# A change to a kernel

A Trainium2 kernel in raw Bass. Each change is traced through the code before it is run; then its result is given, and at the end why.

## The inputs

From the reference program:

~~~python
D_MODEL = 1024
BATCH = 1
SEQ = 128
DEPTH = 2
DEC_BATCH = 1
DEC_SEQ = 256
PAST_LEN = 128
F32 = jnp.float32
NEG = -1e30
GRID_W = 64
HEAD_DIM = 64
SCALE = HEAD_DIM ** -0.5
ROPE_BASE = 10000.0
EPS = 1e-6
HG_HEADS = 4
HG_DK = 64
HG_DV = 64
HG_W = HG_HEADS * HG_DK
HG_CHUNK = 16
WIN_HEADS = 6
WIN_KV = 2
WIN = 128
POOL_GROUPS = 4
POOL_GC = 64
POOL_W = POOL_GROUPS * POOL_GC
POOL_SIZES = (2, 4, 8, 16)
NA_HEADS = 4
NA_KH = 8
NA_KW = 16
NA_QW = 16
NA_SPAN = NA_QW + NA_KW
QBLK = 128
N_BRANCH = 4
BRANCH_W = (HG_W, WIN_HEADS * HEAD_DIM, POOL_W, NA_HEADS * HEAD_DIM)
MIX_W = sum(BRANCH_W)
IN_SIZES = (HG_W, HG_W, HG_W, HG_W, HG_W,
            WIN_HEADS * HEAD_DIM, WIN_KV * HEAD_DIM, WIN_KV * HEAD_DIM,
            POOL_W,
            NA_HEADS * HEAD_DIM, NA_HEADS * HEAD_DIM, NA_HEADS * HEAD_DIM)
IN_COLS = sum(IN_SIZES)
N_EXPERTS = 32
TOP_K = 4
D_EXPERT = 256
D_SHARED = 256
ROUTED_SCALE = 2.5
MOE_BLK = 128
~~~

The reference program's inputs, by name, type and shape:

~~~text
x_prompt: float32 [1, 128, 1024]
x_sample: float32 [1, 256, 1024]
cache_win_k: float32 [1, 2, 128, 2, 64]
cache_win_v: float32 [1, 2, 128, 2, 64]
cache_na_k: float32 [1, 2, 128, 4, 64]
cache_na_v: float32 [1, 2, 128, 4, 64]
state_hgrn: float32 [1, 2, 2, 4, 64, 64]
c: float32 [1, 1024]
c_ctx: float32 [1024]
w_mod: float32 [2, 1024, 6144]
b_mod: float32 [2, 6144]
norm1_g: float32 [2, 1024]
norm2_g: float32 [2, 1024]
w_in: float32 [2, 1024, 2944]
w_mgate: float32 [2, 1024, 4096]
b_mgate: float32 [2, 4096]
hg_lb: float32 [2, 2, 256]
hg_onorm: float32 [2, 64]
win_qn: float32 [2, 64]
win_kn: float32 [2, 64]
win_sink: float32 [2, 6]
pool_w: float32 [2, 4, 64, 64]
pool_scale: float32 [2, 256]
na_qn: float32 [2, 64]
na_kn: float32 [2, 64]
na_rpb: float32 [2, 4, 15, 31]
w_branch: float32 [2, 1152, 1024]
w_out: float32 [2, 1024, 1024]
w_router: float32 [2, 1024, 32]
b_router: float32 [2, 32]
w_eg: float32 [2, 32, 1024, 256]
w_eu: float32 [2, 32, 1024, 256]
w_ed: float32 [2, 32, 256, 1024]
w_sg: float32 [2, 1024, 256]
w_su: float32 [2, 1024, 256]
w_sd: float32 [2, 256, 1024]
~~~

## The kernel

This version passes the check below. Parts that the changes do not touch are left out, as marked.

~~~python
import concourse.bass as bass
from concourse import mybir
from contextlib import ExitStack
import itertools
F32 = mybir.dt.float32
ALU = mybir.AluOpType
ACT = mybir.ActivationFunctionType
AX = mybir.AxisListType
P = 128
D = 1024
KC = D // P
T = 384
# ... lines 13 to 28 left out
DSLOT = 2 * D
HB = P // 2
# ... lines 31 to 33 left out
NBANK = 4
# ... lines 35 to 53 left out
CNA = CN["ident"][0]
class Cursor:
    def __init__(self, order):
        self.order, self.at = order, 0
    def next(self):
        i = self.order[self.at]
        self.at = (self.at + 1) % len(self.order)
        return i
    def restart(self, order=None):
        self.at = 0
        if order is not None:
# ... lines 65 to 71 stand in the diff
    for q, kind in enumerate(PAIR_KINDS):
        if kind == "f":
            jobs.append((full, (2 * q, 2 * q + 1)))
            unit_of[full] = 2 * q
            full += 1
        else:
            for h in range(2):
                jobs.append((half, (2 * q + h,)))
                unit_of[half] = 2 * q + h
                half += 1
    assert full == FULL - 1 and half == NE
    unit_of[FULL - 1] = 2 * len(PAIR_KINDS)
    return jobs, unit_of
JOBS, UNIT_OF = expert_plan()
NPAIR = len(PAIR_KINDS)
NSTAT = 2 * NPAIR
NU = NSTAT + 2 * (1 + EXTRA)
NUX = NU + 2
LOOP_PAIR = 9
DEEP = 5
# ... lines 92 to 99 stand in the diff
    return (1 + x + (x >= LOOP_JOB)) % 4
def loop_slot(l):
    return JOB_SLOTS[l][LOOP_JOB % NSLOT]
LOOP_DOWN = (1 + LOOP_JOB) % 4
def head_place(i):
    if i < 6:
        g = i // 3
        return i % 3, 3, 0, 64 * g, 768 + 64 * g, 64 * g, 2 + i // 2, 64 * (i % 2)
    h = i - 6
    return 4 + h // 2, 6 + h // 2, 1 + h // 2, 64 * (h % 2), 1408 + 64 * h, 128 + 64 * h, 7 + h // 2, 64 * (h % 2)
# ... lines 110 to 119 left out
def attention_fill(l):
# ... lines 121 to 123 left out
    for part in plan:
        step = []
        for x in part:
            step.append(("mod", i) if x == "m" else ("unit", int(x, 16)))
            i += x == "m"
        steps.append(step)
    assert i == len(ATT_MODS[l])
    return steps
def slot_plan():
    free, slots, jobs = list(range(NSLOT)), [], []
    for l in range(DEPTH):
        order, held = [], {}
        def take(name):
            held[name] = free.pop(0)
            order.append(held[name])
        def give(name):
            free.append(held.pop(name))
# ... lines 141 to 163 left out
        slots.append(order)
        jobs.append(free + [held["shared"]])
# ... lines 166 to 182 left out
def build(nc, A, O):
    ctx = ExitStack()
    with ctx:
        def sb(name, shape):
            return ctx.enter_context(nc.sbuf_tensor(name, shape, F32))
        def sem(name):
            return ctx.enter_context(nc.semaphore(name))
# ... lines 190 to 230 left out
        def ib(name, shape, dt):
            return ctx.enter_context(nc.sbuf_tensor(name, shape, dt))
# ... lines 233 to 248 left out
        h2_d = nc.dram_tensor("h2_rows", [T, D], F32, kind="Internal").ap()
        sum_d = [nc.dram_tensor(f"expert_sums{b}", [2 * T, D // 2], F32, kind="Internal").ap() for b in range(2)]
# ... lines 251 to 300 left out
        aT = [ar(P), ar(P)]
        hN = ar(NT, D)
        XG = [ar(D), ar(D)] + [hN[:, t, :] for t in range(NT)]
        XT = [ar(KC, P), ar(KC, P)]
        Y = [ar(D // 2), ar(D // 2)]
        dslot_arena = ar(DSLOT)
        logits = sq[:, 0, :]
        rank_tiles = XT[0].rearrange("p a b -> p (a b)")[0:NE, :]
        above, at_rank, rank_unit = (rank_tiles[:, NE * k:NE * k + NE] for k in range(3))
        rank_rows = rank_tiles[:, 3 * NE:5 * NE]
        key_of, rank_of, cap_of, unit_of_rank = (small[0:NE, 56 + k:57 + k] for k in range(4))
        warmed = small[:, 62:63]
        merged_flat = merged[:, :, :].rearrange("p a b -> p (a b)")
# ... lines 314 to 319 stand in the diff
        nat_flat = nat[:, :, :].rearrange("p a b -> p (a b)")
        dslots = [nat_flat[:, 0:DSLOT], nat_flat[:, DSLOT:2 * DSLOT], dslot_arena,
                  hT[:, :, :].rearrange("p a b -> p (a b)")[:, 0:DSLOT]]
        acc_flat = yT[:, 0:8, :].rearrange("p a b -> p (a b)")
        acc = acc_flat.rearrange("p (t n) -> p t n", n=D)
        acc_second = merged_flat.rearrange("p (t n) -> p t n", n=D)
        acc_now = [sum_d[b].rearrange("(k t p) n -> t p k n", k=2, p=P) for b in range(2)]
        Ylast = XG[(NPAIR - 1 - DEEP + 1) % DEEP].rearrange("p (k n) -> p k n", k=2)
        last_hot = gb[0]
        last_token = small[:, 60:61]
        Ysh = acc_flat.rearrange("p (t n) -> p t n", n=D // 2)
        vb = [ctx.enter_context(nc.psum_tensor(f"vb{i}", [P, 512], F32)) for i in range(NBANK)]
        ab = [ctx.enter_context(nc.psum_tensor(f"ab{i}", [P, 512], F32)) for i in range(NBANK)]
# ... lines 333 to 337 left out
        vfull = [sem(f"vfull{i}") for i in range(NBANK)]
        vfree = [sem(f"vfree{i}") for i in range(NBANK)]
        afull = [sem(f"afull{i}") for i in range(NBANK)]
        afree = [sem(f"afree{i}") for i in range(NBANK)]
# ... lines 342 to 389 left out
        exp_wanted = sem("exp_wanted")
        exp_ready = sem("exp_ready")
        p_ready = sem("p_ready")
        pt_ready = sem("pt_ready")
        s_free = sem("s_free")
        ya_ready = sem("y_from_scalar_ready")
        gb_ready = sem("gb_ready")
        gb_free = sem("gb_free")
        merged_ready = sem("merged_ready")
        sc_ready = sem("sc_ready")
        hid_full = [sem("hid_full0"), sem("hid_full1")]
        si_ready = sem("si_ready")
        a_ready = sem("a_ready")
        at_ready = sem("at_ready")
        acc_ready = sem("acc_ready")
        chosen_ready = sem("chosen_ready")
        logits_ready = sem("logits_evacuated")
        rank_hot_ready, rank_rows_ready = sem("ranks_one_hot_ready"), sem("units_and_capacities_ready")
        h2_stored = sem("h2_stored")
        entries_ready = sem("entries_ready")
        tables_full = sem("unit_tables_full")
        experts_ranked = sem("experts_ranked")
        jobs_sp, jobs_pool, jobs_pe, jobs_act = (sem(f"job_count_ready_{e}") for e in ("sp", "pool", "pe", "act"))
        dloaded = [sem(f"down_slot_loaded{i}") for i in range(4)]
        dfreed = [sem(f"down_slot_freed{i}") for i in range(4)]
        attention_done = sem("attention_read_out")
# ... lines 416 to 421 left out
        shared_full = [sem(f"shared_rows_full{i}") for i in range(2)]
        shared_ready = sem("shared_ready")
        shared_stored = sem("shared_stored")
        rows_out = [sem(f"rows_gathered{i}") for i in range(DEEP)]
# ... lines 426 to 439 left out
        def head_scales(eng, ops, k):
# ... lines 441 to 445 left out
            eng.drain()
# ... lines 447 to 454 left out
        def _(sp):
            cur = Cursor(SLOTS[0])
            def load(parts, s=None):
                s = cur.next() if s is None else s
# ... lines 459 to 465 left out
            for l in range(DEPTH):
# ... lines 467 to 483 left out
                def branch_and_gate(p, u):
                    two, nb = PASSES[p], u // 4
                    if u % 8 == 0:
                        def rows(s):
                            at, parts = 0, []
                            for b in two:
                                y0, n = BRANCH_CHUNKS[b][0], len(BRANCH_CHUNKS[b])
                                parts.append((s[:, 512 * at:512 * (at + n)].rearrange("p (c n) -> p c n", c=n),
# ... lines 492 to 496 left out
                    load(lambda s: [(s[:, 2048 * k:2048 * (k + 1)].rearrange("p (c n) -> p c n", c=KC),
                                     layer("w_mgate").rearrange("(p c) n -> p c n", c=KC)[
                                         :, :, D * b + 256 * nb:D * b + 256 * nb + 256])
# ... lines 500 to 511 left out
                for kind, x in itertools.chain(*attention_fill(l)):
                    if kind == "mod":
                        mods([ATT_MODS[l][x]])
                    elif x % 4 == 0:
# ... lines 516 to 527 left out
                def load_down(i, src):
                    sp.wait_ge(dfreed[i], 1).then_inc(dfreed[i], -1)
# ... lines 530 to 552 left out
        def _(pool):
# ... lines 554 to 564 left out
            for l in range(DEPTH):
# ... lines 566 to 572 left out
                def window(dst, src, h, edge):
                    n = PADU - edge + 1
                    nc.gpsimd.tensor_tensor(dst[..., edge:n], src[..., edge - h:n - h], src[..., edge + h:n + h], ALU.add)
                    pool.drain()
                def mean(g, s):
                    q = slice(64 * (g % 2), 64 * (g % 2) + 64)
                    nc.gpsimd.tensor_tensor(s[q, lo:hi], s[q, lo:hi], inv[q, g // 2, lo:hi], ALU.mult)
                    pool.drain()
                    nc.gpsimd.tensor_tensor(u[q, g // 2, lo:hi], s[q, lo:hi], u[q, g // 2, lo:hi], ALU.subtract)
                    pool.drain()
                nc.gpsimd.tensor_tensor(s2[:, :, 1:PADU], u[:, :, 0:PADU - 1], u[:, :, 1:PADU], ALU.add)
                pool.drain()
# ... lines 585 to 587 left out
                s8, s16 = s2[:, 0, :], s2[:, 1, :]
                window(s8, s4[:, 1, :], 2, 4)
                window(s16, s8, 4, 8)
                mean(2, s8)
                mean(3, s16)
                pool.drain().then_inc(pooled_ready, 1)
                pool.wait_ge(head_roots_ready, 1).then_inc(head_roots_ready, -1)
                head_scales(pool, nc.gpsimd, 1)
                pool.drain().then_inc(na_ready_pe, 1)
                pool.sem_inc(na_ready_act, 1)
                for n in range(SHARED // 2):
                    pool.wait_ge(ups_ready, 1).then_inc(ups_ready, -1)
                    nc.gpsimd.tensor_tensor(aa[n % 2], si[n % 2], ups[n % 2], ALU.mult)
                    pool.drain().then_inc(a_ready, 1)
                for b in range(2):
                    nc.gpsimd.memset(XG[b], 0.0)
                pool.drain()
                pool.wait_ge(h2_stored, 16).then_inc(h2_stored, -16)
                pool.wait_ge(table_ready, 1).then_inc(table_ready, -1)
                for q in range(DEEP):
                    gather(row_index[:, q:q + 1], q, rows_out[q])
                pool.wait_ge(shared_stored, 32).then_inc(shared_stored, -32)
                pool.wait_ge(sums_zeroed, 16).then_inc(sums_zeroed, -16)
                for u in range(NSTAT - 2):
                    if u == 2 * (LOOP_PAIR - 2):
                        pool.wait_ge(jobs_pool, 1).then_inc(jobs_pool, -1)
                        nc.gpsimd.tensor_copy(row_now[:, :], row_index[:, NPAIR:NPAIR + 1])
                        nc.gpsimd.tensor_copy(sum_now[:, :], sum_index[:, NSTAT:NSTAT + 2])
                        pool.drain()
# ... lines 617 to 620 left out
                    if u == 2 * LOOP_PAIR:
                        with pool.Fori(0, job_rounds(pool)) as j:
                            for b in range(2):
                                add(sum_now[:, b:b + 1], b, late_sums_out)
                            pool.drain().then_inc(yj_free[0], 1)
# ... lines 626 to 628 left out
                            pool.drain()
                            pool.wait_ge(late_rows_read, 1).then_inc(late_rows_read, -1)
                            gather_late(late_rows_out)
                            pool.drain().then_inc(late_rows_in[l], 1)
# ... lines 633 to 644 left out
        def _(pe):
            v, a, sl = Cursor(range(NBANK)), Cursor(range(NBANK)), Cursor(SLOTS[0])
            release = []
            def mm(out, lhsT, rhs, start, stop, last=False):
                i = nc.tensor.matmul(out, lhsT, rhs, start=start, stop=stop, skip_group_check=True)
                if release and not last:
                    i.then_inc(release.pop(0), 1)
                return i
            def group(ring, body):
                b = ring.next()
                banks, full, free = (vb, vfull, vfree) if ring is v else (ab, afull, afree)
                pe.wait_ge(free[b], 1).then_inc(free[b], -1)
                last = body(banks[b])
                last.then_inc(full[b], 1)
            def slot():
                s = sl.next()
                if freed[s] in release:
# ... lines 662 to 664 left out
            def flush():
                while release:
                    pe.drain().then_inc(release.pop(0), 1)
            def run(out, pairs, chunks=False):
                for k, (x, y) in enumerate(pairs):
                    if chunks:
                        pe.wait_ge(h_ready, 1).then_inc(h_ready, -1)
                    last = mm(out, x, y, k == 0, k == len(pairs) - 1, k == len(pairs) - 1)
# ... lines 673 to 677 left out
            def mean_square():
                def squares(o):
                    for c in range(KC):
                        pe.wait_ge(sq_ready, 1).then_inc(sq_ready, -1)
                        last = mm(o[:, 0:T], c_("ones"), sq[:, c, :], c == 0, c == KC - 1, c == KC - 1)
                    return last
                group(a, squares)
            def wview(w, c=KC):
                return w[:, 0:c * (SLOT // c)].rearrange("p (c n) -> p c n", c=c)
            def up(b, x, w):
                pe.wait_ge(vfree[b], 1).then_inc(vfree[b], -1)
                wu = w[:, :].rearrange("p (c k n) -> p c k n", c=KC, k=2)
                for c in range(KC):
                    for k in range(2):
                        last = mm(vb[b][HB * k:HB * k + HB, 0:2 * P], x(c), wu[:, c, k, :], c == 0, c == KC - 1, c == KC - 1)
                last.then_inc(hid_full[b], 1)
# ... lines 694 to 705 stand in the diff
                x = XL if b is None else XG[b]
                group(a, lambda o: trans(o, [x[:, P * c:P * c + P] for c in range(4 * g, 4 * g + 4)]))
            for i in range(4):
                pe.sem_inc(dfreed[i], 1)
            for s in range(NSLOT):
                pe.sem_inc(freed[s], 1)
            pe.wait_ge(silu_c_ready, 1).then_inc(silu_c_ready, -1)
            for l in range(DEPTH):
                v.restart(), a.restart()
                def mod_block():
                    s, w = slot()
                    def block(o):
                        for c in range(KC):
                            q = 32 * (c % 4)
                            last = mm(o[q:q + 32, :], scT[:, c, :], wview(w)[:, c, :], c < 4, c >= 4, c == KC - 1)
                        return last
                    group(a, block)
                    release.append(freed[s])
                def mod_turned(rows=mod_rows):
                    pe.wait_ge(mod_rows_ready, 1).then_inc(mod_rows_ready, -1)
                    def fold(o):
                        for n in range(4):
                            last = mm(o[:, 2 * n:2 * n + 2], rows[:, P * n:P * n + P], c_("fold")[:, 0:2], True, True, True)
# ... lines 729 to 731 left out
                def project(i):
# ... lines 733 to 746 left out
                    if i + 1 == len(GROUPS) or GROUPS[i + 1][0] != b:
                        release.append(freed[s])
# ... lines 749 to 761 left out
                for r in range(2):
# ... lines 763 to 770 left out
                    for t in ((0, 1, 2), (0, 2, 1))[r]:
                        pe.wait_ge(vx_ready, 1).then_inc(vx_ready, -1)
                        for pr in range(2):
                            def ds(o):
                                for h2 in range(2):
                                    h = 2 * pr + h2
                                    last = mm(o[64 * h2:64 * h2 + 64, :], kdN[:, t, 64 * h:64 * h + 64], VX[:, h, :],
# ... lines 778 to 782 left out
                    def pair_of_banks():
                        banks = [v.next(), v.next()]
                        for b in banks:
                            pe.wait_ge(vfree[b], 1).then_inc(vfree[b], -1)
                        return banks
                    for t in range(NT):
                        banks = pair_of_banks()
                        for pr in range(2):
                            for h2 in range(2):
                                last = mm(vb[banks[h2]][:, P * pr:P * pr + P], KE[64 * h2:64 * h2 + 64, pr, P * t:P * t + P],
                                          QE[64 * h2:64 * h2 + 64, pr, P * t:P * t + P], True, True, True)
                                if pr == 1:
                                    last.then_inc(vfull[banks[h2]], 1)
                    for t in range(NT):
                        pe.wait_ge(att_ready, 1).then_inc(att_ready, -1)
                        banks = pair_of_banks()
                        for pr in range(2):
                            for h2 in range(2):
                                h = 2 * pr + h2
                                mm(vb[banks[h2]][:, P * pr:P * pr + P].rearrange("p (a b) -> p a b", b=HD), attS[t][:, h, :],
                                   nat[:, t, HD * h:HD * h + HD].unsqueeze(1).to_broadcast([P, 2, HD]), pr == 0, False)
                        for pr in range(2):
                            for g in range(4):
                                row = TC * t + 2 * g + (t > 0) + r
                                for h2 in range(2):
                                    q = slice(64 * h2, 64 * h2 + 64)
                                    last = mm(vb[banks[h2]][32 * g:32 * g + 32, P * pr:P * pr + P],
                                              QX[q, pr, P * t + 32 * g:P * t + 32 * g + 32],
                                              S[q, pr, row:row + 2, :].rearrange("p a b -> p (a b)"), False, True, True)
                                    if pr == 1 and g == 3:
                                        last.then_inc(vfull[banks[h2]], 1)
                pe.wait_ge(pooled_ready, 1).then_inc(pooled_ready, -1)
                for k in range(2):
                    def pmap(o):
                        for h2 in range(2):
                            q = slice(64 * h2, 64 * h2 + 64)
                            mm(o[q, 0:P], poolw[q, k, :], uT[q, k, 8:8 + P], True, True)
                            last = mm(o[q, P:T], poolw[q, k, :], uT[q, k, 152:152 + 256], True, True)
# ... lines 821 to 823 left out
                def gate_of(two, u):
# ... lines 825 to 831 left out
                    if u % 4 == 3:
                        release.append(freed[held["gate"][0]])
                def branch_of(two, u):
# ... lines 835 to 841 left out
                    if u % 8 == 7:
                        release.append(freed[held["branch"][0]])
# ... lines 844 to 865 left out
                def scores(j):
                    at = [head_place(i)[:4] for i in PAIRS[j]]
                    for t in range(NT):
                        banks = [v.next(), v.next()]
                        for b in banks:
                            pe.wait_ge(vfree[b], 1).then_inc(vfree[b], -1)
                        for part in range(1 if t == 0 else 2):
                            for b, (qc, kc, cc, p0) in zip(banks, at):
# ... lines 874 to 876 left out
                                last = mm(vb[b][:, n0:n1], qkT[q, qc, P * t:P * t + P], keys, True, True, True)
                                if part == (t > 0):
                                    last.then_inc(vfull[b], 1)
# ... lines 880 to 895 left out
                for j, pair in enumerate(PAIRS):
# ... lines 897 to 904 left out
                    def pv(o):
                        at = [head_place(i)[4:] for i in pair]
                        for m, (vcol, _, _, op) in enumerate(at):
                            mm(o[op:op + 64, 0:P], nat[:, 0, vcol:vcol + 64], pT[m][:, 0, :], True, True)
                        for t in (1, 2):
                            for k in range(3):
                                for m, (vcol, ccol, _, op) in enumerate(at):
                                    values = (nat[:, 1, vcol:vcol + 64], nat[:, 2, vcol:vcol + 64], vc[:, ccol:ccol + 64])[k]
                                    last = mm(o[op:op + 64, P * t:P * t + P], values, pT[m][:, 1 + 3 * (t - 1) + k, :],
# ... lines 914 to 916 left out
                pe.drain().then_inc(attention_done, 1)
# ... lines 918 to 925 left out
                for c in range(KC):
                    group(v, lambda o: run(o[:, 0:T], [(wview(wo[k // 4][1], 4)[:, k % 4, c:D:KC], merged[:, k, :])
                                                       for k in range(KC)]))
                release.extend([freed[wo[0][0]], freed[wo[1][0]]])
# ... lines 930 to 936 left out
                def router(o):
                    for c in range(KC):
                        pe.wait_ge(h_ready, 1).then_inc(h_ready, -1)
                        q = NE * (c % 4)
                        last = mm(o[q:q + NE, 0:T], wr[:, c, :], hT[:, c, :], c < 4, c >= 4, c == KC - 1)
# ... lines 942 to 944 left out
                def scores_by_token(o):
                    for t in range(NT):
                        last = mm(o[:, NE * t:NE * t + NE], logits[:, P * t:P * t + P], c_("fold"), True, True, True)
# ... lines 948 to 957 left out
                pe.wait_ge(vfree[3], 1).then_inc(vfree[3], -1)
                o = vb[3]
# ... lines 960 to 963 left out
                run(o[0:NE, P:P + 2], [(chosen[:, u, :], c_("ones")[:, 0:2]) for u in range(NT)]).then_inc(vfull[3], 1)
                tokens_turned(3)
                pe.wait_ge(rank_hot_ready, 1).then_inc(rank_hot_ready, -1)
                pe.wait_ge(vfree[2], 1).then_inc(vfree[2], -1)
                mm(vb[2][:, 0:NE], c_("token")[0:NE, 0:1].to_broadcast([NE, P]), at_rank, True, True, True).then_inc(vfull[2], 1)
                tokens_turned(4)
                pe.wait_ge(rank_rows_ready, 1).then_inc(rank_rows_ready, -1)
                pe.wait_ge(vfree[1], 1).then_inc(vfree[1], -1)
                mm(vb[1][:, 0:2 * NE], c_("ones")[0:NE, :], rank_rows, True, True, True).then_inc(vfull[1], 1)
                tokens_turned(5)
                v.restart(), a.restart()
                def down_slot(i):
                    pe.wait_ge(dloaded[i], 16).then_inc(dloaded[i], -16)
                    return dslots[i]
                sg, wg = slot()
                def unit_tables(o):
                    n = NT * TOPK
                    for x in range(n):
                        for at, w in ((0, unit_token), (NUX, unit_weight)):
                            for k in range(2):
                                last = mm(o[HB * k:HB * k + HB, at:at + NUX], row_hot[:, x, :], w[:, x, :],
                                          x == 0 and at == 0, x == n - 1 and at > 0, x == n - 1 and at > 0)
                    return last
                for n in range(SHARED):
                    if n == TABLE_AFTER:
                        pe.wait_ge(entries_ready, 1).then_inc(entries_ready, -1)
                        b = a.next()
# ... lines 991 to 1009 stand in the diff
                    if first:
                        pe.wait_ge(loaded[s], 32).then_inc(loaded[s], -32)
                    up(u % 2, lambda c: XT[u // 2 % 2][:, c, HB * (u % 2):HB * (u % 2) + HB], slots[s])
                    if last:
                        release.append(freed[s])
                def unit_down(u, i, first, last):
                    if first:
                        pe.wait_ge(dloaded[i], 16).then_inc(dloaded[i], -16)
                    down(u % 2, dslots[i])
                    if last:
                        release.append(dfreed[i])
                def late_jobs():
                    pe.wait_ge(jobs_pe, 1).then_inc(jobs_pe, -1)
                    with pe.Fori(0, job_rounds(pe)):
                        pe.wait_ge(late_rows_in[l], 1).then_inc(late_rows_in[l], -1)
                        turned(None, 0)
                        turned(None, 1)
                        pe.wait_ge(late_xt_ready, 1).then_inc(late_xt_ready, -1)
                        pe.wait_ge(loaded[loop_slot(l)], 32).then_inc(loaded[loop_slot(l)], -32)
                        for u in range(2):
                            up(u, lambda c: XT[1 - LOOP_PAIR % 2][:, c, HB * u:HB * u + HB], slots[loop_slot(l)])
                        release.append(freed[loop_slot(l)])
                        flush()
                        hidden(0)
                        hidden(1)
                        pe.wait_ge(dloaded[LOOP_DOWN], 16).then_inc(dloaded[LOOP_DOWN], -16)
                        down(0, dslots[LOOP_DOWN])
                        down(1, dslots[LOOP_DOWN])
                        release.append(dfreed[LOOP_DOWN])
                        flush()
                before = None
                for x, (_, units) in enumerate(JOBS):
# ... lines 1042 to 1046 left out
                    for u in units:
# ... lines 1048 to 1051 left out
                        if u // 2 + 1 < NPAIR:
                            if u % 2 == 0:
                                rows_gathered(u // 2 + 1)
                            turned((u // 2 + 1) % DEEP, u % 2)
                        hidden(u % 2)
# ... lines 1057 to 1061 left out
                def last_pair_down():
# ... lines 1063 to 1066 left out
                    for k in range(2):
                        pe.wait_ge(vfree[2 + k], 1).then_inc(vfree[2 + k], -1)
                        for i in range(2):
                            for b in range(2):
                                last = mm(vb[2 + k][HB * b:HB * b + HB, :], aT[b][:, HB * i:HB * i + HB],
                                          dslots[w[b]][:, D * i + 512 * k:D * i + 512 * k + 512], i == 0, i == 1, i == 1)
                        last.then_inc(vfull[2 + k], 1)
                    release.extend([dfreed[w[0]], dfreed[w[1]]])
# ... lines 1075 to 1080 left out
                sums = [(v, v.next()) for _ in range(4)] + [(a, a.next()) for _ in range(4)]
                for c, (ring, b) in enumerate(sums):
                    bank, free = (vb[b], vfree[b]) if ring is v else (ab[b], afree[b])
                    pe.wait_ge(free, 1).then_inc(free, -1)
                    for k in range(2):
                        mm(bank[HB * k:HB * k + HB, 0:T], Ylast[:, k, c:D // 2:KC], last_hot, True, False)
                for c, (ring, b) in enumerate(sums):
                    bank, full = (vb[b], vfull[b]) if ring is v else (ab[b], afull[b])
                    for t in range(NT):
                        if c == 0:
                            pe.wait_ge(acc_added, 1).then_inc(acc_added, -1)
                        last = mm(bank[:, P * t:P * t + P], acc[:, t, c:D:KC], ident, False, t == NT - 1)
                    last.then_inc(full, 1)
# ... lines 1094 to 1096 left out
        def _(act):
            a = Cursor(range(NBANK))
            f = nc.scalar.activation
            def empty(body):
                b = a.next()
                act.wait_ge(afull[b], 1).then_inc(afull[b], -1)
                body(ab[b]).then_inc(afree[b], 1)
            def tell(s):
                act.drain().then_inc(s, 1)
            def warm(fn):
                act.drain()
                f(warmed, c_("eps"), fn)
            for b in range(NBANK):
# ... lines 1110 to 1118 left out
            for l in range(DEPTH):
# ... lines 1120 to 1135 left out
                def root():
                    empty(lambda o: f(rstd[:, :], o[:, 0:T], ACT.Sqrt, bias=c_("eps"), scale=1.0 / D))
# ... lines 1138 to 1143 left out
                def mod_row(rows=mod_rows[:, :]):
                    empty(lambda o: f(rows, o[:, :], ACT.Copy))
# ... lines 1146 to 1164 left out
                for dst, fn in ((qT, ACT.Copy), (sig[0], ACT.Sigmoid), (sig[1], ACT.Sigmoid)):
                    for pr in range(2):
                        empty(lambda o: f(dst[:, pr, :], o[:, 0:T], fn))
                tell(gates_in)
                def projected(i):
                    _, tr, c0, n, t = GROUPS[i]
                    if c0 in (1024, 1152):
                        empty(lambda o: f(gT[:, (c0 - 1024) // P, :], o[:, 0:T], ACT.Silu))
                    elif tr:
                        k = (c0 - 1920) // P
                        def padded(o):
                            f(uT[:, k, 8:8 + P], o[:, 0:P], ACT.Copy)
                            return f(uT[:, k, 152:152 + 256], o[:, P:T], ACT.Copy)
                        empty(padded)
                    else:
                        empty(lambda o: f(nat[:, t, nat_col(c0):nat_col(c0) + n], o[:, 0:n], ACT.Copy))
                def gates(two, u):
                    act.wait_ge(gb_free, 1).then_inc(gb_free, -1)
                    col = two[u // 2 % 2] * KC + 2 * (u // 4) + u % 2
                    empty(lambda o: f(gb[u % 2], o[:, 0:T], ACT.Sigmoid, bias=s_("bmg")[:, col:col + 1]))
                    tell(gb_ready)
                for r in range(2):
# ... lines 1187 to 1203 left out
                    for i, t in enumerate(((0, 1, 2), (0, 2, 1))[r]):
                        if i > 0:
                            act.wait_ge(vx_read, 1).then_inc(vx_read, -1)
                        elif l == 0 and r == 0:
# ... lines 1208 to 1237 left out
                for t in range(NT):
                    for k in range(2):
                        empty(lambda o: f(qkT[:, 4 * k:4 * k + 4, P * t:P * t + P],
                                          o[:, :].rearrange("p (a b) -> p a b", b=P), ACT.Copy))
# ... lines 1242 to 1259 left out
                for j, pair in enumerate(PAIRS):
                    for m in range(2):
                        empty(lambda o: f(pT[m][:, 0:4, :], o[:, :].rearrange("p (a b) -> p a b", b=P), ACT.Copy))
                        empty(lambda o: f(pT[m][:, 4:7, :], o[:, 0:T].rearrange("p (a b) -> p a b", b=P), ACT.Copy))
# ... lines 1264 to 1270 left out
                    def out_of(o):
                        for i in pair:
                            yc, op = head_place(i)[6:]
                            last = f(yT[op:op + 64, yc, :], o[op:op + 64, 0:T], ACT.Copy)
                        return last
                    empty(out_of)
# ... lines 1277 to 1285 left out
                held = [a.next() for _ in GAP_MODS[l][2:]]
                shift(1)
                empty(lambda o: f(logits, o[:, 0:T], ACT.Copy))
                tell(logits_ready)
                for b in held:
                    act.wait_ge(afull[b], 1).then_inc(afull[b], -1)
                    f(mod_pair[0], ab[b][:, :], ACT.Copy).then_inc(afree[b], 1)
                    tell(mod_rows_ready)
                empty(lambda o: f(sc[:, :, :], o[:, 0:NT * NE].rearrange("p (a b) -> p a b", b=NE), ACT.Sigmoid))
                tell(sc_ready)
                for t in range(NT):
                    for g in range(2):
                        empty(lambda o: f(hN[:, t, 512 * g:512 * g + 512], o[:, :], ACT.Copy))
                act.drain()
                act.dma_start(h2_d.rearrange("(t p) n -> p t n", p=P), hN[:, :, :]).then_inc(h2_stored, 16)
                warm(ACT.Silu)
                a.restart()
# ... lines 1303 to 1337 stand in the diff
                        for g in range(2):
                            turned(1 - LOOP_PAIR % 2, g, late_xt_ready, late_rows_read)
                        for u in range(2):
                            silus(u).then_inc(si_ready, 1)
                        for u in range(2):
                            transposed(u)
                for u in range(NSTAT):
                    if u == 2 * LOOP_PAIR:
                        late_jobs()
                    silus(u % 2).then_inc(si_ready, 1)
                    if u // 2 + 1 < NPAIR:
                        turned((u // 2 + 1) % 2, u % 2)
# ... lines 1350 to 1360 left out
        def _(dve):
            v = Cursor(range(NBANK))
            vec = nc.vector
            def settle():
                dve.drain()
            def tell(s):
                dve.drain().then_inc(s, 1)
            def empty(body):
                b = v.next()
                dve.wait_ge(vfull[b], 1).then_inc(vfull[b], -1)
                body(vb[b]).then_inc(vfree[b], 1)
            for b in range(NBANK):
                dve.sem_inc(vfree[b], 1)
# ... lines 1374 to 1382 left out
            dve.drain().then_inc(x_ready, KC)
            for l in range(DEPTH):
# ... lines 1385 to 1407 left out
                def modulated(lm, b):
# ... lines 1409 to 1413 left out
                    empty(add)
# ... lines 1415 to 1422 left out
                def norm(k):
                    for c in range(KC):
                        for g, (t0, t1) in enumerate(((0, P), (P, T))):
                            last = vec.scalar_tensor_tensor(hT[:, c, t0:t1], xT[:, c, t0:t1], modA[:, k, c, g:g + 1],
# ... lines 1427 to 1449 left out
                for t in range(NT):
                    empty(lambda o: vec.tensor_copy(nat[:, t, 0:256], o[:, 0:256]))
# ... lines 1452 to 1462 left out
                for r in range(2):
# ... lines 1464 to 1492 left out
                    for t in range(NT):
                        empty(lambda o: vec.tensor_copy(kdN[:, t, :], o[:, 0:256]))
                    tell(kdn_ready)
                    for base, n, src in ((0, 8, None), (9, 16, s0)):
                        row = base + (n if r else 0)
                        if src is None:
# ... lines 1499 to 1502 left out
                    for t in ((0, 1, 2), (0, 2, 1))[r]:
                        b0, b1 = v.next(), v.next()
                        dve.wait_ge(vfull[b0], 1).then_inc(vfull[b0], -1)
                        dve.wait_ge(vfull[b1], 1).then_inc(vfull[b1], -1)
                        dve.sem_inc(vx_read, 1)
                        order = range(TC) if r == 0 else range(TC - 1, -1, -1)
                        for c in order:
                            row = TC * t + c + (t > 0)
                            for pr, b in ((0, b0), (1, b1)):
                                last = vec.scalar_tensor_tensor(
                                    S[:, pr, row + 1 - r, :], S[:, pr, row + r, :],
                                    tot[:, NCH * pr + TC * t + c:NCH * pr + TC * t + c + 1],
                                    vb[b][:, HD * c:HD * c + HD], ALU.mult, ALU.add)
                            settle()
                        dve.sem_inc(vfree[b0], 1)
                        dve.sem_inc(vfree[b1], 1)
# ... lines 1519 to 1522 left out
                    for t in range(NT):
                        for h2 in range(2):
                            m = c_("mask1" if r else "mask0")
                            empty(lambda o: vec.tensor_tensor(attS[t][:, h2:4:2, :], o[:, 0:256].rearrange("p (a b) -> p a b", b=P),
                                                              m.unsqueeze(1).to_broadcast([P, 2, P]), ALU.mult))
                        tell(att_ready)
                    for t in range(NT):
                        banks = [v.next(), v.next()]
                        for b in banks:
                            dve.wait_ge(vfull[b], 1).then_inc(vfull[b], -1)
                        def heads_of(b, k):
                            return vb[b][:, 0:2 * P].rearrange("p (a b) -> p a b", b=P)[:, :, HD * k:HD * k + HD]
# ... lines 1535 to 1541 left out
                        for h2, b in enumerate(banks):
                            dst = oN[:, t, h2:4:2, :]
                            vec.scalar_tensor_tensor(dst, heads_of(b, 1), parity[:, 1:2], dst, ALU.mult, ALU.add)\
                                .then_inc(vfree[b], 1)
                tell(o_ready)
                dve.sem_inc(bias_wanted, 1)
                for k in range(2):
                    empty(lambda o: vec.tensor_scalar(yT[:, 5 + k, :], o[:, 0:T], s_("pscale")[:, k:k + 1], None, ALU.mult))
# ... lines 1550 to 1559 left out
                def recurrence_branch():
                    for pr in range(2):
                        empty(lambda o: vec.scalar_tensor_tensor(yT[:, pr, :], o[:, 0:T], s_("onorm"), gT[:, pr, :],
                                                                 ALU.mult, ALU.mult))
                    tell(rec_y_ready)
                def gated(p, u):
                    m, g = merged[:, 2 * (u // 4) + u % 2, :], gb[u % 2]
                    dve.wait_ge(gb_ready, 1).then_inc(gb_ready, -1)
                    if p == 0 and u // 2 % 2 == 0:
                        empty(lambda o: vec.tensor_tensor(m, o[:, 0:T], g, ALU.mult))
                    else:
                        empty(lambda o: vec.tensor_tensor(g, o[:, 0:T], g, ALU.mult))
# ... lines 1572 to 1620 left out
                def scaled(j):
                    if j >= 2:
                        dve.wait_ge(s_free, 1).then_inc(s_free, -1)
                    for t in range(NT):
                        for m, i in enumerate(PAIRS[j]):
                            x = scored[j % 2][m][t]
                            if t == 0:
                                empty(lambda o: vec.tensor_scalar(x, o[:, 0:P], SCALE, None, ALU.mult))
                            else:
                                add = wm[:, t - 1, :] if i < 6 else biasD[:, 2 * (i - 6) + t - 1, :]
                                empty(lambda o: vec.scalar_tensor_tensor(x, o[:, 0:T], SCALE, add, ALU.mult, ALU.add))
# ... lines 1632 to 1652 left out
                def fill(step, open_mod):
                    for kind, x in step:
                        if kind == "unit":
                            gated(0, x)
                        if open_mod is not None:
# ... lines 1658 to 1675 left out
                def residual(s, take=empty):
# ... lines 1677 to 1706 left out
                dve.wait_ge(vfull[3], 1).then_inc(vfull[3], -1)
                pos = vb[3][:, 0:NT * NE].rearrange("p (a b) -> p a b", b=NE)
                cnt = vb[3][:, NT * NE:NT * NE + NE]
                experts, numbers = slice(0, NE), c_("jobs")[0:NE, 0:NE]
                vec.scalar_tensor_tensor(key[experts, :], cnt[experts, :], float(NE), numbers, ALU.mult, ALU.subtract)
                vec.scalar_tensor_tensor(key_of, vb[3][experts, P:P + 1], float(NE), c_("token")[experts, 0:1], ALU.mult, ALU.subtract)
# ... lines 1713 to 1727 left out
                dve.wait_ge(vfull[2], 1).then_inc(vfull[2], -1)
                ranked = vb[2][0:1, 0:NE]
                vec.tensor_scalar(job_expert[:, 0:NE], ranked, float(FAR), None, ALU.add)
                vec.tensor_scalar(job_expert[:, NE:NE + 1], ranked[:, FULL - 1:FULL], float(FAR), None, ALU.add)\
                    .then_inc(vfree[2], 1)
# ... lines 1733 to 1741 left out
                vec.tensor_scalar(block_of[:, :, :], pos, float(HB), None, ALU.is_ge)
                dve.wait_ge(vfull[1], 1).then_inc(vfull[1], -1)
                vec.tensor_copy(unit_and_cap, vb[1][:, 0:2 * NE]).then_inc(vfree[1], 1)
                settle()
                vec.scalar_tensor_tensor(key, cap, -float(HB), cnt, ALU.mult, ALU.add)
                for k in range(2, T // HB):
                    vec.scalar_tensor_tensor(block_of[:, :, :], pos, float(HB * k), block_of[:, :, :], ALU.is_ge, ALU.add)
                    settle()
                vec.tensor_scalar(nextra, key, 1.0, None, ALU.is_ge)
                vec.tensor_scalar(place[:, :, :], block_of[:, :, :], 1.0 - HB * P, None, ALU.mult)
# ... lines 1752 to 1760 left out
                dve.sem_inc(vfree[3], 1)
# ... lines 1762 to 1798 left out
                vec.tensor_tensor(row_hot, row_k.unsqueeze(2).to_broadcast([P, n, HB]),
                                  c_("jobs")[:, 0:HB].unsqueeze(1).to_broadcast([P, n, HB]), ALU.is_equal)
# ... lines 1801 to 1817 left out
                def weighted(b, g):
                    dve.wait_ge(si_ready, 1).then_inc(si_ready, -1)
                    vec.scalar_tensor_tensor(aa[b], vb[b][:, P:2 * P], g, si[b], ALU.mult, ALU.mult)\
                        .then_inc(vfree[b], 1)
                    tell(a_ready)
                def out_rows(b, dst):
                    dve.wait_ge(vfull[2 + b], 1).then_inc(vfull[2 + b], -1)
                    vec.tensor_copy(dst, vb[2 + b][:, :]).then_inc(vfree[2 + b], 1)
                def unit_rows(b):
                    dve.wait_ge(yj_free[b], 1).then_inc(yj_free[b], -1)
                    out_rows(b, Y[b])
                    tell(yj_ready)
                def unit_indices():
                    dve.wait_ge(tables_full, 1).then_inc(tables_full, -1)
                    o = ab[TABLE_BANK]
                    for k in range(2):
                        q = slice(HB * k, HB * k + HB)
                        vec.tensor_scalar(row_index[q, :], o[q, k:NUX:2], float(FAR), None, ALU.add)
                        vec.tensor_scalar(sum_index[q, :], o[q, 0:NUX], float(FAR + T * k), None, ALU.add)
                    dve.drain().then_inc(table_ready, 1)
                    vec.tensor_copy(unit_gate[:, :], o[:, NUX:2 * NUX]).then_inc(afree[TABLE_BANK], 1)
                for n in range(SHARED // 2, SHARED):
# ... lines 1840 to 1848 stand in the diff
                        unit_rows((u - 1) % 2)
                        with dve.Fori(0, job_rounds(dve)) as j:
                            for b in range(2):
                                weighted(b, unit_gate[:, bass.ds(2 * j + (NSTAT + b), 1)])
                            for b in range(2):
                                unit_rows(b)
                    weighted(u % 2, unit_gate[:, u:u + 1])
                    if u > 0 and u != 2 * LOOP_PAIR and u < NSTAT - 1:
                        unit_rows((u - 1) % 2)
                v.restart()
                vec.tensor_copy(last_token, row_index[:, NPAIR - 1:NPAIR])
                settle()
                for t in range(SHARED):
                    vec.tensor_scalar(last_hot[:, HB * t:HB * t + HB], c_("jobs")[:, 0:HB], last_token, -float(HB * t),
                                      ALU.subtract, ALU.is_equal)
                for k in range(2):
                    out_rows(k, Ylast[:, k, :])
# ... lines 1866 to 1872 left out
                spare = Cursor(range(NBANK))
                for _ in TAIL_MODS if l == 0 else ():
                    spare.next()
                left = list(range(KC))
                def take_sum(add):
                    c = left.pop(0)
                    if c < KC // 2:
                        return empty(add)
                    b = spare.next()
# ... lines 1882 to 1889 left out
def constants():
# ... lines 1891 to 1928 left out
    put("eps", np.full((P, 1), EPS))
# ... lines 1930 to 1936 left out
def kernel(**inputs):
# ... lines 1938 to 1952 left out
    wm = a["w_mod"].reshape(L_, D, 6, P, KC)
    h["w_mod"] = np.swapaxes(wm, -1, -2).reshape(L_, D, 6 * D)
    bm = a["b_mod"].reshape(L_, 6, P, KC).transpose(0, 2, 1, 3)
    sink = np.concatenate([a["win_sink"], np.full((L_, 4), NEG, np.float32)], axis=1)
# ... lines 1957 to 1970 left out
    h["zeros"] = np.zeros((2 * T, D // 2), np.float32)
# ... lines 1972 to 1978 left out
    def down_tiles(w):
        return np.swapaxes(w.reshape(-1, 2, P, D), 1, 2).reshape(-1, P, DSLOT)
# ... lines 1981 to 1995 left out
    y = np.transpose(o["yT"], (2, 0, 1)).reshape(T, D)
# ... lines 1997 to 2000 left out
~~~

## The check

Each version is built for the chip and then run in the instruction-level simulator with its race detector on. The run must end, and the outputs must be finite and agree with the reference within bounds. A version can fail by a data race, a semaphore race, a deadlock, NaN or inf, wrong values, a read of memory that it has not written, or a refusal by the build. The simulator fills memory that was never written with NaN and refuses most reads of bytes that still belong to an earlier tile.

## Change 1, to the kernel above

~~~diff
--- before.py
+++ after.py
@@ -65,7 +65,7 @@
             self.order = order
 FULL = 8
 EXTRA = 18
-PAIR_KINDS = "fhhfh" * 3 + "fhhh"
+PAIR_KINDS = "hfhhf" * 3 + "hfhh"
 def expert_plan():
     jobs, unit_of = [], [0] * NE
     full, half = 0, FULL
@@ -92,8 +92,8 @@
 LOOP_JOB = sum(units[0] < 2 * LOOP_PAIR for _, units in JOBS)
 SHARED = T // HB
 PIECE = 1024
-TABLE_AFTER = 3
-TABLE_BANK = TABLE_AFTER % NBANK
+TABLE_AFTER = 4
+TABLE_BANK = (TABLE_AFTER - 1) % NBANK
 def job_slot(l, x):
     return JOB_SLOTS[l][(x + (x >= LOOP_JOB)) % NSLOT]
 def job_down(x):
@@ -314,6 +314,7 @@
         eq = merged_flat[:, 0:NT * TOPK * NE]
         extra_after = merged_flat[0:1, 0:EXTRA * NE].rearrange("p (a b) -> p a b", b=NE)
         XL = merged_flat[:, 4 * T:4 * T + D]
+        aT_shared = [merged_flat[:, 4 * T + D + P * k:4 * T + D + P * k + P] for k in range(SHARED - 2)] + aT
         row_hot = arena[:, used[0] - DSLOT - D:used[0] - DSLOT][:, 0:NT * TOPK * HB].rearrange("p (a b) -> p a b", b=HB)
         unit_hot, unit_token, unit_weight = (x[:, 0:NT * TOPK * NUX].rearrange("p (a b) -> p a b", b=NUX) for x in
                                              (XT[0].rearrange("p a b -> p (a b)"), XT[1].rearrange("p a b -> p (a b)"), XL))
@@ -694,12 +695,13 @@
             def hidden(b):
                 pe.wait_ge(a_ready, 1).then_inc(a_ready, -1)
                 group(a, lambda o: trans(o, [aa[b]]))
-            def down(b, w, full=vfull[2:]):
+            def down(b, w, full=vfull[2:], left=None):
+                left = aT[b] if left is None else left
                 pe.wait_ge(at_ready, 1).then_inc(at_ready, -1)
                 pe.wait_ge(vfree[2 + b], 1).then_inc(vfree[2 + b], -1)
                 for i in range(2):
                     for k in range(2):
-                        last = mm(vb[2 + b][HB * k:HB * k + HB, :], aT[b][:, HB * i:HB * i + HB],
+                        last = mm(vb[2 + b][HB * k:HB * k + HB, :], left[:, HB * i:HB * i + HB],
                                   w[:, D * i + 512 * k:D * i + 512 * k + 512], i == 0, i == 1, i == 1)
                 last.then_inc(full[b], 1)
             def turned(b, g):
@@ -991,19 +993,20 @@
                         pe.wait_ge(afree[b], 1).then_inc(afree[b], -1)
                         unit_tables(ab[b]).then_inc(tables_full, 1)
                     up(n % 2, lambda c: hT[:, c, HB * n:HB * n + HB], wg)
-                    if n == 0:
-                        wd_ = down_slot(0)
-                    else:
-                        down((n - 1) % 2, wd_, shared_full if n <= SHARED // 2 else vfull[2:])
-                    hidden(n % 2)
+                    if n > 0:
+                        hidden((n - 1) % 2)
                 release.extend([freed[sg], h_read])
-                down((SHARED - 1) % 2, wd_)
-                release.append(dfreed[0])
+                hidden((SHARED - 1) % 2)
+                wd_ = down_slot(0)
                 def rows_gathered(q):
                     pe.wait_ge(rows_out[q % DEEP], 16 * (l * len(range(q % DEEP, NPAIR, DEEP)) + q // DEEP + 1))
-                rows_gathered(0)
-                turned(0, 0)
-                turned(0, 1)
+                for n in range(SHARED):
+                    if n == SHARED - 2:
+                        rows_gathered(0)
+                        turned(0, 0)
+                        turned(0, 1)
+                    down(n % 2, wd_, shared_full if n < SHARED // 2 else vfull[2:], aT_shared[n])
+                release.append(dfreed[0])
                 def unit_up(u, s, first, last):
                     if u % 2 == 0:
                         pe.wait_ge(xt_ready, 1).then_inc(xt_ready, -1)
@@ -1303,35 +1306,36 @@
                 def silus(b):
                     act.wait_ge(hid_full[b], 1).then_inc(hid_full[b], -1)
                     return f(si[b], vb[b][:, 0:P], ACT.Silu)
-                def transposed(b):
-                    empty(lambda o: f(aT[b], o[:, 0:P], ACT.Copy))
+                def transposed(b, to=None):
+                    empty(lambda o: f(aT[b] if to is None else to, o[:, 0:P], ACT.Copy))
                     tell(at_ready)
                 def turned(b, g, ready=xt_ready, free=xg_free):
                     empty(lambda o: f(XT[b][:, 4 * g:4 * g + 4, :], o[:, :].rearrange("p (a b) -> p a b", b=P), ACT.Copy))
                     if g == 1:
                         act.drain().then_inc(ready, 1)
                         tell(free)
-                for n in range(SHARED):
+                for n in range(SHARED + 1):
                     b = n % 2
-                    if n == TABLE_AFTER:
-                        a.next()
                     if n < SHARED // 2:
                         silus(b)
                         f(ups[b], vb[b][:, P:2 * P], ACT.Copy).then_inc(vfree[b], 1)
                         tell(ups_ready)
-                    else:
+                    elif n < SHARED:
                         silus(b).then_inc(si_ready, 1)
-                    if 0 < n <= SHARED // 2:
-                        act.wait_ge(shared_full[1 - b], 1).then_inc(shared_full[1 - b], -1)
-                        f(Ysh[:, n - 1, :], vb[3 - b][:, :], ACT.Copy).then_inc(vfree[3 - b], 1)
-                    transposed(b)
+                    if n == TABLE_AFTER:
+                        a.next()
+                    if n > 0:
+                        transposed(1 - b, aT_shared[n - 1])
+                for n in range(SHARED // 2):
+                    act.wait_ge(shared_full[n % 2], 1).then_inc(shared_full[n % 2], -1)
+                    f(Ysh[:, n, :], vb[2 + n % 2][:, :], ACT.Copy).then_inc(vfree[2 + n % 2], 1)
+                turned(0, 0)
+                turned(0, 1)
                 act.wait_ge(shared_ready, 1).then_inc(shared_ready, -1)
                 act.drain()
                 for k in range(2):
                     act.dma_start(sum_d[0][T * k:T * k + T, :].rearrange("(t p) n -> p t n", p=HB), Ysh[HB * k:HB * k + HB, :, :])\
                         .then_inc(shared_stored, 16)
-                turned(0, 0)
-                turned(0, 1)
                 def late_jobs():
                     act.wait_ge(jobs_act, 1).then_inc(jobs_act, -1)
                     with act.Fori(0, job_rounds(act)):
@@ -1840,9 +1844,8 @@
                     if n == TABLE_AFTER:
                         unit_indices()
                     weighted(n % 2, 1.0)
-                    if n > SHARED // 2:
-                        out_rows((n - 1) % 2, Ysh[:, n - 1, :])
-                out_rows((SHARED - 1) % 2, Ysh[:, SHARED - 1, :])
+                for n in range(SHARED // 2, SHARED):
+                    out_rows(n % 2, Ysh[:, n, :])
                 tell(shared_ready)
                 for u in range(NSTAT):
                     if u == 2 * LOOP_PAIR:
~~~

### Trace

1. The diff, in order.
- `PAIR_KINDS` is permuted; it drives `JOBS`, `UNIT_OF`, `LOOP_JOB`, `job_down` and `LOOP_DOWN`.
- `TABLE_AFTER` goes from 3 to 4, and `TABLE_BANK` becomes `(TABLE_AFTER - 1) % NBANK`.
- `aT_shared` is new: views at the end of `merged_flat`, then `aT`.
- `down` takes a `left` operand.
- PE shared phase: `hidden(n-1)` now follows `up(n)`, and every `down` moves after the loop. `turned(0, ·)` sits before the fifth `down`.
- ACT: seven trips, `transposed` one trip late, the `Ysh` copies after the loop, and `turned` before the shared store.
- DVE: the `out_rows` calls come after the `weighted` loop.

2. Job plan. "hfhhf" * 3 + "hfhh" has 19 letters: 2·3+1 = 7 f and 3·3+3 = 12 h. `full` ends at 7 = FULL - 1 and `half` at 8+24 = 32 = NE, so the assertion holds. Pairs 0 to 8 are h f h h f h f h h, giving `LOOP_JOB` = 3+12 = 15 against 14 before. Hence `LOOP_DOWN` = 16 % 4 = 0, job 14 uses 15 % 4 = 3 and job 15 uses 17 % 4 = 1. The ring stays in sequence. The last pair is still h, so `last_pair_down` still has two slots. The SP lines for these loads are left out; every printed formula is parametric.

3. Space of `aT_shared`. SHARED = 384/64 = 6, so k = 0..3. The base is 4·384+1024 = 2560 and the last end is 2560+512 = 3072. `acc_second` views `merged_flat` as 3 × 1024 = 3072, so the views just fit. `XL` is 1536:2560 and `unit_weight` needs 12·78 = 936 of it; `eq` is 0:384 and `extra_after` 0:576. No overlap. ACT writes each `aT_shared[n]` before `at_ready`, and PE reads it after that. The output projection's PE reads of `merged` precede the hidden groups whose `afull` gates those writes. Closed on printed lines.

4. `ab` banks, both cursors restarted at 0. PE: hidden 0, 1, 2 take banks 0, 1, 2 on trips 1, 2, 3. Trip 4 gives bank 3 to the tables, then hidden(3) takes bank 0, trip 5 bank 1, and the trailing hidden bank 2. `turned(0,0)` takes 3 and `turned(0,1)` takes 0. ACT: `transposed` takes 0, 1, 2; on trip 4 `a.next()` skips 3 before `transposed` takes 0, then 1 and 2; `turned` takes 3 and 0. `TABLE_BANK` = 3 agrees, and DVE releases `afree[3]`. Every index matches.

5. Can the moved `down` calls deadlock? `down(0)` and `down(1)` fill vb[2] and vb[3] with `shared_full`. ACT, after its sixth `transposed`, copies each and increments `vfree`. `down(2)` waits for the first copy and `down(3)` for the second; `down(3)` signals `vfull[3]` to DVE. `rows_gathered(0)` needs Pool's gathers, which wait on `table_ready` and `h2_stored`, both raised without any down. `down(4)` waits for ACT's third copy, `down(5)` for DVE's `out_rows(1, Ysh[3])`. No cycle appears. `at_ready` may climb to several, but only ACT raises it, in order, after a drain.

6. Does the late `transposed` leave `si` or `aa` exposed? ACT writes si[0] on trip 2 after trip 1's `transposed`, which required PE's `hidden(0)` and so Pool's product for n = 0. si[1] on trip 3 follows the `transposed` for n = 1. DVE's write to aa[1] for n = 3 follows `up(3)`, issued after `hidden(1)` read aa[1]; the Trainium skill's tensor engine page states that matmuls complete in program order. These three rewrites close.

7. `a_ready` has two producers. Pool: `pool.drain().then_inc(a_ready, 1)` for n = 0, 1, 2. DVE: `weighted` ends with `tell(a_ready)` for n = 3, 4, 5. PE's `hidden` does `pe.wait_ge(a_ready, 1).then_inc(a_ready, -1)`. What keeps DVE's first increment behind PE's consumption of Pool's third?

8. Before the change, trip 2 was `up(2)`, `down(1)`, `hidden(2)`, then trip 3 `up(3)`. `hidden(2)` consumed Pool's third increment before `up(3)` could raise `hid_full[1]`, so the chain `up(3)` → silu → `si_ready` → `weighted(1)` → `a_ready` lay strictly after it.

9. After the change the PE order is `up(2)`, `hidden(1)`, `up(3)`, `hidden(2)`. `up(3)` waits only on `vfree[1]`, which ACT released on trip 1. It signals `hid_full[1]`. ACT's trip 2 does silu, the `ups` copy, `tell(ups_ready)` and `transposed` for n = 1, which needs only `hidden(1)`. ACT's trip 3 then does `silus(1)` and `si_ready` += 1. DVE at n = 3 waits on `si_ready`, not on Pool, computes aa[1], drains and raises `a_ready`.

10. Pool meanwhile takes the third `ups_ready`, multiplies into aa[0] and raises `a_ready`. No edge joins this increment to DVE's. After `hidden(1)` the value is 0; either Pool's or DVE's +1 satisfies the wait in `hidden(2)`. If DVE's comes first, PE transposes aa[0] while Pool may still be writing it. Does ACT's trip 3 wait hide this? Its `transposed` for n = 2 comes after `silus(1).then_inc(si_ready, 1)`, too late to gate DVE. The `entries_ready` wait comes only on trip 4. The architecture overview in the Trainium skill says that engines run in parallel and synchronise only through semaphores, so Pool and DVE stay unordered here.

11. The remaining DVE increments, n = 4 and 5, share one producer in order. `vfree[2]` and `vfree[3]` have ACT then DVE as producers, but each later increment depends on a `down` that consumed the earlier one, so they close. ACT's early `turned` writes XT[0], while the tables read it; PE issues the tables earlier, and bank 3's release confirms completion.

12. Weighing: slots, banks, space and progress hold. The fault is on `a_ready`, where a wait for Pool's third product can be met by DVE's first. The missing order exists on every schedule, even when Pool happens to arrive first; the matching race on aa[0] follows only from a wrong match. With the race detector on, the semaphore race is the forecast first failure.

Verdict before the run: it fails with a semaphore race (chance of passing: 6 in 100).

### Result

The version failed with a semaphore race.

~~~text
SemaphoreRace: DVE (I-13180) increments semaphore 186:a_ready from 0 to 1 and is not ordered after PE (I-5442)'s wait for it >= 1, which can be met by Pool (I-2984) (incremented it to 1) and also by this update: on hardware the wait may pass after either.
~~~

## Trying a fix

Step 10 found it, with steps 7 and 9: PE (I-5442) is the wait on `a_ready` in `hidden(2)`, Pool (I-2984) the third product, DVE (I-13180) `weighted` for n = 3. Issuing `hidden(2)` before `up(3)` supplies the missing order without another semaphore.

~~~diff
--- before.py
+++ after.py
@@ -993,6 +993,8 @@
                         pe.wait_ge(afree[b], 1).then_inc(afree[b], -1)
                         unit_tables(ab[b]).then_inc(tables_full, 1)
+                    if n == SHARED // 2:
+                        hidden((n - 1) % 2)
                     up(n % 2, lambda c: hT[:, c, HB * n:HB * n + HB], wg)
-                    if n > 0:
+                    if n > 0 and n != SHARED // 2:
                         hidden((n - 1) % 2)
                 release.extend([freed[sg], h_read])
~~~

DVE's first increment now follows PE's third wait through `up(3)`, `hid_full[1]`, the silu and `si_ready`. The `hidden` calls keep their order, so banks 0, 1, 2, then 3 for the tables, still match. Pool's third product needs only `up(2)`, so no cycle appears. The other five `hidden` calls stay late. The remaining risk is a second fault in the left-out SP lines, the permuted plan or the use of `merged_flat`. Chance of passing: 85 in 100.

The patched version passed the check.

The pass confirms that order for `a_ready`; the patched version was not run on a chip. The patch cures the fault but adds more order than needed: `up(3)`, and not just DVE's increment, now waits for Pool, so their overlap is lost. A signal that Pool raises after its third increment of `a_ready`, and that DVE awaits before its own first, would also serve. "Pool's third product needs only `up(2)`" leaves out that ACT reaches that trip through `transposed`, which needs `hidden(0)`; PE issues `hidden(0)` before `up(2)`, so no cycle follows.

## Why change 1 failed

The deciding rule, which the message states, is that an increment able to meet a wait which another one met must be ordered after that wait; an order after the increments that the wait counted would also do. PE's program order protected these lines before. A chip could be harmed: with DVE first, PE could read `aa[0]` before Pool has finished it, since the Trainium skill's architecture overview says engines synchronise only through semaphores.

The trace in hindsight. The forecast was right. Steps 7 to 10 decided it. One sentence of step 10 is too strong: after `hidden(1)` the value need not be 0, since Pool's third product follows `up(2)` and may raise `a_ready` before `hidden(1)` has taken the second. Nothing forces that, so the fault stands.

Step 11 is true for the shared blocks where it says "`vfree[2]` and `vfree[3]` have ACT then DVE as producers". It leaves out that DVE had already released both banks earlier in the layer, `vfree[2]` after `ranked` and `vfree[3]` by `dve.sem_inc(vfree[3], 1)`. The patched version keeps the same banks and `down` order, and its pass settles that point, and those on space, the bank cursors and deadlock, for the check. Step 11 is false where it says that the tables read XT[0]: `unit_tables` reads `row_hot`, `unit_token` in `XT[1]` and `unit_weight` in `XL`, while `XT[0]` holds `unit_hot`, which that function does not read. Step 2 rested partly on left-out load lines.

To carry over. When a consumer's wait is moved later past an instruction that starts another engine's work, list every producer of that semaphore and check that the next producer's increment is still ordered after the consumer's wait for the previous one, or after the increments which that wait counts.
